# A change to a kernel

A Trainium2 kernel in raw Bass. Each change is traced through the code before it is run; then its result is given, and at the end why.

## The inputs

From the reference program:

~~~python
D_MODEL = 1024
BATCH = 1
SEQ = 128
DEPTH = 2
DEC_BATCH = 1
DEC_SEQ = 512
PAST_LEN = 256
GRID_W = 64
D_FF = 2816
FOUR_GROUPS = 4
FOUR_GROUP_DIM = 64
D_FOUR = FOUR_GROUPS * FOUR_GROUP_DIM
N_HEADS = 8
QK_NOPE = 64
QK_ROPE = 32
V_DIM = 64
Q_RANK = 384
KV_RANK = 256
N_BRANCH = 2
IN_W = D_FOUR + Q_RANK + KV_RANK + QK_ROPE + N_BRANCH * D_MODEL
N_MOD = 9
ROPE_BASE = 10000.0
EPS = 1e-6
Q_BLOCK = 128
kernel_name = "hybrid_fnet_mla_macaron_step"
_drawn_inputs = setup_inputs
def setup_inputs(seed: int = 0) -> dict:
    key = jax.random.key(seed)
    ks = iter(jax.random.split(key, 40))
    def nrm(shape, scale=1.0):
        return jax.random.normal(next(ks), shape, jnp.float32) * scale
    def gain(shape):
        return 1.0 + 0.05 * jax.random.normal(next(ks), shape, jnp.float32)
    L, D = DEPTH, D_MODEL
    return {
        "x_prompt": nrm((BATCH, SEQ, D)),
        "x_sample": nrm((DEC_BATCH, DEC_SEQ, D)),
        "cache_ckv": nrm((DEC_BATCH, DEPTH, PAST_LEN, KV_RANK)),
        "cache_krope": nrm((DEC_BATCH, DEPTH, PAST_LEN, QK_ROPE)),
        "c": nrm((DEC_BATCH, D)),
        "c_ctx": nrm((D,)),
        "w_mod": nrm((L, D, N_MOD * D), 0.5 * D ** -0.5),
        "b_mod": nrm((L, N_MOD * D), 0.01),
        "norm_ffn1": gain((L, D)),
        "w_ffn1_gate": nrm((L, D, D_FF), D ** -0.5),
        "w_ffn1_up": nrm((L, D, D_FF), D ** -0.5),
        "w_ffn1_down": nrm((L, D_FF, D), D_FF ** -0.5),
        "norm_mix": gain((L, D)),
        "w_in": nrm((L, D, IN_W), D ** -0.5),
        "w_four": nrm((L, D_FOUR, D), D_FOUR ** -0.5),
        "q_norm": gain((L, Q_RANK)),
        "w_uq": nrm((L, Q_RANK, N_HEADS * (QK_NOPE + QK_ROPE)), Q_RANK ** -0.5),
        "kv_norm": gain((L, KV_RANK)),
        "w_ukv": nrm((L, KV_RANK, N_HEADS * (QK_NOPE + V_DIM)), KV_RANK ** -0.5),
        "w_attn_proj": nrm((L, N_HEADS * V_DIM, D), (N_HEADS * V_DIM) ** -0.5),
        "w_out": nrm((L, D, D), D ** -0.5),
        "norm_ffn2": gain((L, D)),
        "w_ffn2_gate": nrm((L, D, D_FF), D ** -0.5),
        "w_ffn2_up": nrm((L, D, D_FF), D ** -0.5),
        "w_ffn2_down": nrm((L, D_FF, D), D_FF ** -0.5),
        "final_norm": gain((D,)),
    }
def setup_inputs(seed=0):
    import zlib
    import numpy as np
    out = dict(_drawn_inputs(seed))
    spreads = {}
    factors = {'cache_ckv': 7.291,
     'cache_krope': 8.0,
     'b_mod': 3.78,
     'norm_ffn1': 5.409,
     'q_norm': 8.0,
     'norm_ffn2': 5.074}
    for name, (base, spread) in spreads.items():
        noise = np.random.default_rng([zlib.crc32(name.encode()), seed]).standard_normal(out[name].shape)
        drawn = base * np.exp(spread * noise) if base else spread * noise
        out[name] = __import__('jax').numpy.asarray(drawn.astype(out[name].dtype))
    for name, factor in factors.items():
        out[name] = (out[name] * factor).astype(out[name].dtype)
    return out
~~~

## The kernel

This version passes the check below. Parts that the changes do not touch are left out, as marked.

~~~python
import numpy as np
import concourse.bass as bass
from concourse import mybir
from concourse.alu_op_type import AluOpType as ALU
from contextlib import ExitStack
F32 = mybir.dt.float32
F32R = mybir.dt.float32r
ACT = mybir.ActivationFunctionType
AX = mybir.AxisListType
P = 128
DEPTH = 2
D = 1024
KT = D // P
D_FF = 2816
FH = D_FF // P // 2
SAMPLE, PROMPT, PAST = 512, 128, 256
T = SAMPLE + PROMPT
# ... lines 18 to 20 left out
PRO = S2
STEP = S2 + PROMPT
TOK = [0, P, STEP, STEP + P, PRO]
KEYS = T + PAST
GRID_W = 64
HEADS, NOPE, ROPE, VD = 8, 64, 32, 64
QK = NOPE + ROPE
Q_RANK, KV_RANK = 384, 256
QT, CT = Q_RANK // P, KV_RANK // P
D_FOUR, FD = 256, 64
FT = D_FOUR // P
OT = HEADS * VD // P
EPS = 1e-6
SCALE = float(QK) ** -0.5
N_MOD = 9
MOD_BATCHES, MOD_COLS = 6, 384
# ... lines 37 to 39 left out
IN_W = KT * P
CHAN_W = 2 * P
PDFT_W = 2 * P
SDFT_W = 2 * SAMPLE
HEAD_W = QT * P + CT * (NOPE + VD)
MERGE_W = (2 * KT + OT + FT) * P // 2
OUT_W = KT * P
SLOT = DOWN_W
FFN_PAIRS = 2 * (FH + KT // 2)
# ... lines 49 to 51 left out
CREDIT = 2
UPD = 5 * KT
START = 1
XUPD0 = KT
# ... lines 56 to 64 stand in the diff
def two(v):
    return bass.AP(v.tensor, v.offset, [v.ap[0], (STEP, 2), (1, S2)])
def pro(v):
    return v[:, PRO:PRO + PROMPT]
def groups(*views):
    return [(0, [two(v) for v in views]), (1, [pro(v) for v in views])]
def build(nc, i, o):
    ctx = ExitStack()
    with ctx:
        def sb(name, shape, dt=F32, where=ctx):
            return where.enter_context(nc.sbuf_tensor(name, shape, dt))
        def sem(name):
            return ctx.enter_context(nc.semaphore(name))
# ... lines 78 to 80 left out
        w_hi = [sb(f"w_hi{s}", [P, SLOT], F32R) for s in range(2)]
        w_lo = [sb(f"w_lo{s}", [P, SLOT], F32R) for s in range(2)]
        tmp = sb("tmp", [P, 6 * T])
        sq, std, ta, tb, lat_std, acc = [tmp[:, n * T:(n + 1) * T] for n in range(6)]
        rstd = sb("rstd", [P, T])[:]
# ... lines 86 to 91 stand in the diff
        bmod = sb("bmod", [P, DEPTH, N_MOD * KT])
        gains = sb("gains", [P, DEPTH * 3 + 1, KT])
        lat_gain = sb("lat_gain", [P, DEPTH, QT + CT])
        mod = sb("mod", [P, 2, N_MOD * KT])
# ... lines 96 to 102 stand in the diff
        with ExitStack() as ffn:
            a_hi, a_lo = sb("a_hi", [P, FH, T], F32R, ffn), sb("a_lo", [P, FH, T], F32R, ffn)
            wm = [sb(f"wm{s}", [P, MB], F32, ffn) for s in range(2)]
# ... lines 106 to 109 left out
        with ExitStack() as mix:
            fr_hi, fr_lo = sb("fr_hi", [P, FT, T], F32R, mix), sb("fr_lo", [P, FT, T], F32R, mix)
            with ExitStack() as fin:
                fourier_in = [sb(f"fourier_in{c}", [P, T], F32, fin)[:] for c in range(FT)]
            with ExitStack() as four:
                uv_hi = sb("uv_hi", [P, UNITS, 2 * FT * P], F32R, four)
                uv_lo = sb("uv_lo", [P, UNITS, 2 * FT * P], F32R, four)
# ... lines 117 to 136 left out
        q32 = tmp[:, 2 * SAMPLE:2 * SAMPLE + T]
# ... lines 138 to 146 left out
        ps = ctx.enter_context(nc.psum_tensor("ps", [P, 8 * 512], F32))
        def bank(b, n0=0, n1=512):
            return ps[:, b * 512 + n0:b * 512 + n1]
        def pair(j):
            return ps[:, j * 1024 + 512 - HALF:j * 1024 + 512 + HALF]
        def pairb(j):
            return ps[:, j * 1024 + 512 - HALF:j * 1024 + 512 - HALF + TB]
        def shifts(j, p0=0):
            return ps[p0:P, j * 1024 + 512 + HALF:j * 1024 + 512 - HALF + TB]
# ... lines 156 to 160 left out
        s_chunk = sem("chunk_used")
# ... lines 162 to 164 left out
        s_modacc = sem("mod_products_added")
        s_modmm, s_modrow, s_modt, s_mod = sem("mod_rows_summed"), sem("mod_rows_copied"), \
# ... lines 167 to 173 stand in the diff
        s_hhi, s_hlo, s_bhi, s_blo = sem("h_hi_ready"), sem("h_ready"), sem("shift_hi_ready"), sem("shift_ready")
        s_gsc, s_usc, s_latsc = sem("gate_scaled"), sem("up_scaled"), sem("latent_scaled")
# ... lines 176 to 180 left out
        s_lrstd, s_latn, s_nhi, s_nlo = sem("latent_rstd"), sem("latent_normed"), \
# ... lines 182 to 186 left out
        s_chan, s_uvhi, s_uvlo = sem("channel_dft"), sem("uv_hi"), sem("uv_ready")
        s_frhi, s_frlo = sem("fourier_hi"), sem("fourier_ready")
        s_qmm, s_q32, s_rot = sem("q_product"), sem("q_copied"), sem("q_rotate_step")
        s_qhi, s_qlo, s_khi, s_klo = sem("q_hi_ready"), sem("q_ready"), sem("k_hi_ready"), sem("k_ready")
        s_vt, s_vmm, s_v = sem("values_copied"), sem("values_turned"), sem("values_ready")
        s_s, s_max, s_nmhi, s_nmlo = sem("rough_scores_ready"), sem("row_maximum"), \
            sem("maximum_hi"), sem("maximum_ready")
# ... lines 194 to 201 left out
        s_out, s_y = sem("outputs_written"), sem("y_ready")
# ... lines 203 to 206 left out
        def _(sp):
# ... lines 208 to 225 left out
            for l in range(0, DEPTH):
                base = l * LAYER_PAIRS
                ffn_chunks(l, 0, base)
                mixp = base + FFN_PAIRS
                def mixer_load(n, src):
                    load(mixp + n // 2, n % 2, MIX_WIDTHS[n], src)
                for n, tile in enumerate(IN_ORDER):
# ... lines 233 to 241 stand in the diff
                    for s in range(2):
                        load(mixp + MERGE_P + t, s, MERGE_W, i["w_merge"][l, t, s])
                for t in range(0, KT // 2):
                    for s in range(2):
                        load(mixp + OUT_P + t, s, OUT_W, i["w_out"][l, t * 2 + s])
                ffn_chunks(l, 1, mixp + MIX_PAIRS)
            for k in range(KT):
                sp.wait_ge(s_y, k + 1)
                sp.dma_start(o["y"][:, k], x[:, k, :]).then_inc(s_out, 16)
            sp.wait_ge(s_out, 16 * (2 * DEPTH + KT))
        @block.gpsimd
        def _(pool):
            pool.sem_inc(s_split, CREDIT)
            pool.sem_inc(s_rot, START)
            nc.gpsimd.memset(ones[:], 1.0).then_inc(s_fill, 1)
            nc.gpsimd.memset(eps[:], EPS).then_inc(s_fill, 1)
            nc.gpsimd.memset(cond[:], 0.0).then_inc(s_fill, 1)
            nc.gpsimd.memset(ident[:], 0.0).then_inc(s_fill, 1)
# ... lines 260 to 265 left out
            def rotate(hd):
                pool.wait_ge(s_q32, hd + 1)
                nc.gpsimd.tensor_tensor(rot[NOPE:QK], q32[QK:P], rope_tab[QK:P, :], ALU.mult).then_inc(s_rot, 1)
                pool.wait_ge(s_rot, hd * 3 + 1 + START)
                nc.gpsimd.tensor_tensor(q32[NOPE:QK], q32[NOPE:QK], rope_tab[NOPE:QK, :], ALU.mult).then_inc(s_rot, 1)
                pool.wait_ge(s_rot, hd * 3 + 2 + START)
                nc.gpsimd.tensor_tensor(q32[NOPE:QK], q32[NOPE:QK], rot[NOPE:QK], ALU.add).then_inc(s_rot, 1)
# ... lines 273 to 275 left out
        def _(pe):
            pe.sem_inc(s_chunk, CREDIT)
            pe.sem_inc(s_wmused, CREDIT)
            for started in (s_modmm, s_modt):
                pe.sem_inc(started, START)
            def product(outs, whi, wlo, xhi, xlo, first, last):
                for n, (out, v) in enumerate(zip(outs, xhi)):
                    nc.tensor.matmul(out, whi, v, start=first, stop=False)
                for out, v in zip(outs, xlo):
                    nc.tensor.matmul(out, whi, v, start=False, stop=False)
                for out, v in zip(outs, xhi):
                    mm = nc.tensor.matmul(out, wlo, v, start=False, stop=last)
                return mm
            def w_tile(s, n):
                return w_hi[s][:, n * P:(n + 1) * P], w_lo[s][:, n * P:(n + 1) * P]
            def dense(out, s, tiles, xhi, xlo, before=None, first=True, last=True):
                for n, (wt, k) in enumerate(tiles):
                    if before:
                        before(k)
                    mm = product(halves(out), *w_tile(s, wt), halves(xhi[:, k, :]), halves(xlo[:, k, :]),
                                 first and n == 0, last and n == len(tiles) - 1)
                return mm
            def chunk(p, s):
                pe.wait_ge(s_split, p * 2 + s + 1 + CREDIT)
            def norm_sum(nn):
                pe.wait_ge(s_acc, (nn + 1) * (KT + 1))
                for n in range(2):
                    mm = nc.tensor.matmul(halves(pair(3))[n], ones[:], halves(acc)[n], start=True, stop=True)
                mm.then_inc(s_sum, 1)
# ... lines 305 to 308 left out
            def mod_step(e, k):
# ... lines 310 to 313 left out
                for j in range(4):
                    mm = nc.tensor.matmul(bank(4)[32 * j:32 * j + 32, 0:MOD_COLS], cond[:, k, :],
                                          wm_start[n][:, j * MOD_COLS:(j + 1) * MOD_COLS],
                                          start=(k == 0), stop=(k == KT - 1))
                mm.then_inc(s_wmused, 1)
            def mod_sum(e):
                pe.wait_ge(s_modacc, (e - 1) * (KT + 1) + CREDIT)
                pe.wait_ge(s_modrow, e + START)
                for g in range(2):
                    for j in range(4):
                        mm = nc.tensor.matmul(bank(4)[32 * j:32 * j + 32, 0:MOD_COLS], pick[:, g, :],
                                              mod_acc[:, g, j * MOD_COLS:(j + 1) * MOD_COLS],
                                              start=(g == 0), stop=(g == 1))
                mm.then_inc(s_modmm, 1)
            def mod_turn(e):
                pe.wait_ge(s_modrow, e + 1 + START)
                pe.wait_ge(s_mod, e + START)
                for b in range(MOD_COLS // P):
                    mm = nc.tensor.transpose(bank(5)[:, b * P:(b + 1) * P], mod_row[:, b * P:(b + 1) * P], ident[:])
                mm.then_inc(s_modt, 1)
            def ffn_step(l, f, base, nn, hidden_mods, down_mods):
                every = [(k, k) for k in range(KT)]
                for half in range(2):
                    up = base + half * (FH + KT // 2)
                    g0 = (l * 2 + f) * 2 * FH + half * FH
                    def hidden_tile(t, first):
# ... lines 340 to 346 left out
                        dense(pairb(0), 0, every, h_hi, h_lo,
                              (lambda k: arriving(nn, k)) if first and not half else None).then_inc(s_chunk, 1)
# ... lines 349 to 352 left out
                        dense(pairb(1), 1, every, h_hi, h_lo).then_inc(s_chunk, 1)
# ... lines 354 to 361 left out
                    def down_tile(p, s, tile, mods=None):
# ... lines 363 to 370 left out
                        dense(pair(s), s, [(k, k) for k in range(FH)], a_hi, a_lo, before).then_inc(s_chunk, 1)
# ... lines 372 to 379 left out
            def mixer_step(l, mixp, nn):
                c0, hd0 = 2 * mixp, l * HEADS
                def mixer_chunk(n):
                    chunk(mixp + n // 2, n % 2)
                for n in range(8):
                    mixer_chunk(n)
# ... lines 386 to 390 left out
                    dense(pairb(n % 2), n % 2, [(k, k) for k in range(KT)], h_hi, h_lo,
                          (lambda k: arriving(nn, k)) if n == 0 else None).then_inc(s_chunk, 1)
                    if n in (QT, QT + CT):
                        pe.wait_ge(s_lacc, l * 3 + (2 if n == QT else 3))
                        for m in range(2):
                            mm = nc.tensor.matmul(halves(pair(2 + n // 5))[m], ones[:], halves(lat_acc)[m],
# ... lines 397 to 406 stand in the diff
                pe.wait_ge(s_flo, (l + 1) * FT)
                bd_hi, bd_lo = w_hi[1][:, 0:CHAN_W], w_lo[1][:, 0:CHAN_W]
                for t in range(UNITS):
                    if t == 3:
                        pe.wait_ge(s_q32, hd0 + 1)
                    if t == 4:
                        pe.wait_ge(s_uvlo, l * UNITS + 1)
                    for c in range(FT):
                        tok = slice(TOK[t], TOK[t] + P)
# ... lines 416 to 443 stand in the diff
                rough(hd0, 2, 0)
                rough(hd0, 3, 0)
# ... lines 446 to 451 stand in the diff
                    attend(l, h, mixp)
                pe.wait_ge(s_exp, (hd0 + HEADS) * 7)
                for m in range(0, KT):
                    n0 = l * KT + m
                    def gate_f():
                        chunk(mixp + MERGE_P + m, 0)
                        pe.wait_ge(s_sgf, n0 + START)
                        dense(pairb(0), 0, [(k, k) for k in range(KT)], h_hi, h_lo).then_inc(s_gf, 1)
                    def attn_out():
                        pe.wait_ge(s_p2, n0 + START)
                        pe.wait_ge(s_olo, (l + 1) * OT)
                        dense(pair(1), 0, [(KT + k, k) for k in range(3)], ot_hi, ot_lo, last=False).then_inc(s_chunk, 1)
                        chunk(mixp + MERGE_P + m, 1)
# ... lines 465 to 477 left out
                    dense(pair(3), 1, [(KT + 1 + k, k) for k in range(FT)], fr_hi, fr_lo).then_inc(s_chunk, 1)
                upd0 = XUPD0 + l * UPD + 2 * KT
                for t in range(0, KT // 2):
                    for s in range(2):
                        chunk(mixp + OUT_P + t, s)
                        pe.wait_ge(s_xupd, upd0 + t * 2 + s - 1)
                        pe.wait_ge(s_p2 if s else s_sgf, (l + 1) * KT + START)
                        dense(pair(s), s, [(k, k) for k in range(KT)], m_hi, m_lo,
                              lambda k: pe.wait_ge(s_mlo, l * KT + k + 1 + START)).then_inc(s_chunk, 1)
# ... lines 487 to 493 stand in the diff
            def keys_values(s):
                n1 = KEYS // 2
                for c in range(CT):
                    mm = product([bank(5 + n, 0, n1) for n in range(2)], *w_tile(s, QT + c),
                                 [cn_hi[:, c, n * n1:(n + 1) * n1] for n in range(2)],
                                 [cn_lo[:, c, n * n1:(n + 1) * n1] for n in range(2)], c == 0, c == CT - 1)
                mm.then_inc(s_chunk, 1)
            def turn_values(hd):
                pe.wait_ge(s_vt, hd + 1)
                pe.wait_ge(s_q32, hd + 1)
                for n, col in enumerate(TOK[0:4] + [T, T + P, PRO]):
                    mm = nc.tensor.transpose(bank(4, n * VD, (n + 1) * VD), vt[NOPE:P, col:col + P], ident[NOPE:P, NOPE:P])
                mm.then_inc(s_vmm, 1)
            def rough(hd, u, even_bank):
# ... lines 508 to 513 left out
                else:
                    pe.wait_ge(s_max, hd * UNITS + u - 1)
                qh, kh = q_hi[hd % 2][0:QK, TOK[u]:TOK[u] + P], k_hi[hd % 2]
                b = 5 if u % 2 else even_bank
                if u < 4:
                    nc.tensor.matmul(bank(b), qh, two(kh[0:QK, :]), start=True, stop=True)
                    mm = nc.tensor.matmul(bank(b + 1, 0, PAST), qh, kh[0:QK, T:KEYS], start=True, stop=True)
                else:
                    mm = nc.tensor.matmul(bank(b, 0, P), qh, kh[0:QK, PRO:PRO + P], start=True, stop=True)
# ... lines 523 to 530 stand in the diff
                hd, following = l * HEADS + h, h + 1 < HEADS
                t0, b = hd * 7, hd % 2
                c1 = head_chunk(h + 1)
                key_cols = TOK[0:4] + [T, T + P, PRO]
                def scores(j):
                    if j == 0:
                        pe.wait_ge(s_rowc, hd + 1)
                        pe.wait_ge(s_qlo, hd + 1)
                        if h == 1:
                            pe.wait_ge(s_k1lo, l + 1)
# ... lines 541 to 546 stand in the diff
                    out = bank(j % 2) if j < 6 else bank(j % 2, 0, P)
                    of = two if j < 6 else pro
                    product([out], k_hi[b][0:QK + 2, keys], k_lo[b][0:QK + 2, keys], [of(q_hi[b][0:QK + 2])],
                            [of(q_lo[b][0:QK + 2])], True, True).then_inc(s_st, 1)
                def values(j):
                    if j == 0:
                        pe.wait_ge(s_v, hd + 1)
                        pe.wait_ge(s_o32, hd)
                        if h == 0:
                            pe.wait_ge(s_frlo, (l + 1) * 3)
                    pe.wait_ge(s_exp, t0 + j + 1)
                    out, v_in = (bank(7), ex[j % 2]) if j < 6 else (bank(1 if following else 3, 0, P), ex[j % 2][:, 0:P])
                    nc.tensor.matmul(out, vals[b][:, j, :], v_in, start=j in (0, 6), stop=j in (5, 6)).then_inc(s_pv, 1)
# ... lines 560 to 567 stand in the diff
                values(0)
                scores(2)
                values(1)
                scores(3)
                if following:
# ... lines 573 to 576 left out
                if following:
# ... lines 578 to 599 left out
            pe.wait_ge(s_cond, 1)
# ... lines 601 to 612 left out
        def _(act):
            for started in (s_modrow, s_silu, s_sgf, s_sga):
                act.sem_inc(started, START)
            def weight_hi(g):
                if g >= TOTAL:
                    return
                s, w = g % 2, WIDTHS[g]
                act.wait_ge(s_raw[s], (g // 2 + 1) * 16)
                act.wait_ge(s_chunk, g + 1)
                nc.scalar.activation(w_hi[s][:, 0:w], raw[s][:, 0:w], ACT.Copy).then_inc(s_whi, 1)
# ... lines 623 to 626 left out
            def mod_copy(e, first=False):
                if first:
                    act.wait_ge(s_wmused, (e + 1) * KT + CREDIT)
# ... lines 630 to 632 left out
                nc.scalar.activation(mod_row[:], bank(4, 0, MOD_COLS), ACT.Copy).then_inc(s_modrow, 1)
            def rms(nn):
                act.wait_ge(s_sum, nn + 1)
                nc.scalar.activation(std, pair(3), ACT.Sqrt, scale=1.0 / D, bias=eps[:, 0:1]).then_inc(s_std, 1)
            def split_shift(nn, j):
                act.wait_ge(s_coef, nn + 1)
                nc.scalar.activation(h_hi[:, :, T:TB], mod[:, :, 3 * j * KT:(3 * j + 1) * KT].rearrange("p g k -> p k g"),
                                     ACT.Copy).then_inc(s_bhi, 1)
# ... lines 641 to 650 left out
            def ffn_step(l, f, base, nn, hidden_mods, down_mods):
                for half in range(2):
# ... lines 653 to 656 left out
                    def hidden_tile(t):
# ... lines 658 to 664 left out
                        nc.scalar.activation(a_hi[:, bass.ds(t, 1), :], prod, ACT.Copy).then_inc(s_ahi, 1)
# ... lines 666 to 688 left out
            def mixer_step(l, mixp, nn):
                rms(nn)
                c0, hd0, n5 = 2 * mixp, l * HEADS, l * (QT + CT)
                act.wait_ge(s_chunk, used(mixp, 0))
# ... lines 693 to 704 left out
                def square(n):
# ... lines 706 to 708 left out
                    nc.scalar.activation(lat_acc if n in (0, QT) else lat_sq, lat[:, n, :], ACT.Square).then_inc(s_lsq, 1)
                def root(nsum, width):
                    act.wait_ge(s_lsum, l * 2 + nsum + 1)
                    if nsum:
                        act.wait_ge(s_latn, n5 + QT)
                    else:
                        act.wait_ge(s_pastlo, (l + 1) * 2)
                    nc.scalar.activation(lat_std, pair(2 + nsum), ACT.Sqrt, scale=1.0 / width,
                                         bias=eps[:, 0:1]).then_inc(s_lstd, 1)
                def latent_hi(t):
                    act.wait_ge(s_latn, n5 + t + 1)
                    hi = qn_hi[:, t, :] if t < QT else cn_hi[:, t - QT, 0:T]
                    nc.scalar.activation(hi, lat[:, t, :], ACT.Copy).then_inc(s_nhi, 1)
# ... lines 722 to 726 left out
                nc.scalar.activation(cn_hi[:, :, T:KEYS], past_c, ACT.Copy).then_inc(s_pasthi, 1)
                nc.scalar.activation(k0_hi[QK:QK + 2, :], ones[QK:QK + 2, 0:1].to_broadcast([2, KEYS]), ACT.Copy)
                nc.scalar.activation(k0_hi[NOPE:QK, T:KEYS], past_k[NOPE:QK, :], ACT.Copy).then_inc(s_pasthi, 1)
# ... lines 730 to 736 left out
                for t in range(QT):
                    latent_hi(t)
                copied(5)
# ... lines 740 to 745 stand in the diff
                for t in range(QT, QT + CT):
                    latent_hi(t)
                act.dma_start(o["ckv"][l], lat[:, QT:QT + CT, PRO:PRO + PROMPT]).then_inc(s_out, 16)
# ... lines 749 to 782 stand in the diff
                for m in range(0, KT):
                    n0 = l * KT + m
                    for scaled, buf, b, ready in ((s_gfsc, sgf, bias_a, s_sgf), (s_gasc, sga, bias_b, s_sga)):
# ... lines 786 to 789 left out
                        if scaled is s_gfsc:
                            weight_hi(2 * (mixp + MERGE_P + m) + 2)
                    weight_hi(2 * (mixp + MERGE_P + m) + 3)
                    act.wait_ge(s_m, n0 + 1)
                    nc.scalar.activation(m_hi[:, bass.ds(m, 1), :], p1, ACT.Copy).then_inc(s_mhi, 1)
                split_shift(nn + 1, 2)
                upd0 = XUPD0 + l * UPD + 2 * KT
                for k in range(0, KT):
                    weight_hi(2 * (mixp + OUT_P) + k + 2)
                    prepare(nn + 1, k, upd0 + k + 1)
# ... lines 800 to 808 stand in the diff
                nc.scalar.activation(q_hi[hd % 2][0:QK, :], q32[0:QK], ACT.Copy).then_inc(s_qhi, 1)
            def keys(hd, mixp, n):
                def both(v):
                    return v.rearrange("p (a n) -> p a n", a=2)
                act.wait_ge(s_chunk, 2 * mixp + n + 1 + CREDIT)
                act.wait_ge(s_st, (hd - 1) * 7 if hd else 0)
                kv = both(ps[:, 5 * 512:7 * 512])[:, :, 0:KEYS // 2]
                nc.scalar.activation(both(k_hi[hd % 2][0:NOPE, :]), kv[0:NOPE], ACT.Copy).then_inc(s_khi, 1)
            def values_copy(hd):
                act.wait_ge(s_vmm, hd)
                for n in range(2):
                    ins = nc.scalar.activation(vt[NOPE:P, n * KEYS // 2:(n + 1) * KEYS // 2],
                                               bank(5 + n, 0, KEYS // 2)[NOPE:P], ACT.Copy)
                ins.then_inc(s_vt, 1)
            def values(hd):
# ... lines 824 to 826 left out
                nc.scalar.activation(vals[hd % 2][:, :, c:c + VD], bank(4, 0, 7 * VD).rearrange("p (a n) -> p a n", a=7),
                                     ACT.Copy).then_inc(s_v, 1)
            def maximum_hi(hd):
                act.wait_ge(s_max, (hd + 1) * UNITS)
                act.wait_ge(s_row, hd)
                nc.scalar.activation(nm2[:, :, 0], nmx[:], ACT.Copy).then_inc(s_nmhi, 1)
            def maximum_copy(hd):
                act.wait_ge(s_row, hd + 1)
                nc.scalar.activation(q_hi[hd % 2][QK:QK + 2, :], ps[0:2, 5 * 512:5 * 512 + T], ACT.Copy).then_inc(s_rowc, 1)
            def o_copy(hd):
# ... lines 837 to 840 left out
                for dst, rows in ((o32, o_rows), (sums, s_rows)):
                    nc.scalar.activation(two(dst[o_rows]), bank(7)[rows].rearrange("p (a n) -> p a n", a=2), ACT.Copy)
                    ins = nc.scalar.activation(pro(dst[o_rows]), bank(1 if (hd + 1) % HEADS else 3, 0, P)[rows], ACT.Copy)
                ins.then_inc(s_o32, 1)
            def o_hi(l, t):
                act.wait_ge(s_on, l * OT + t + 1)
                nc.scalar.activation(ot_hi[:, t, :], o32[:], ACT.Copy).then_inc(s_ohi, 1)
            def attend(l, h, mixp):
                hd, following = l * HEADS + h, h + 1 < HEADS
                t0 = hd * 7
                def exponent(j):
# ... lines 852 to 854 left out
                    nc.scalar.activation(ex[j % 2][:, 0:n], bank(j % 2, 0, n), ACT.Exp).then_inc(s_exp, 1)
                if following:
# ... lines 857 to 862 stand in the diff
                exponent(3)
                if following:
# ... lines 865 to 871 stand in the diff
                exponent(5)
# ... lines 873 to 880 stand in the diff
                    act.wait_ge(s_condin, 16)
                    act.wait_ge(s_fill, 8)
                    nc.scalar.activation(cond[:, :, 0:2], cond_in[:], ACT.Silu).then_inc(s_cond, 1)
# ... lines 884 to 889 stand in the diff
                nc.scalar.activation(sq, x[:, k, :], ACT.Square).then_inc(s_sq, 1)
            for g in range(2):
                weight_hi(g)
# ... lines 893 to 907 left out
        def _(dve):
# ... lines 909 to 911 left out
            dve.sem_inc(s_modacc, CREDIT)
            tt, stt = nc.vector.tensor_tensor, nc.vector.scalar_tensor_tensor
            def weight_lo(g):
                if g >= TOTAL:
                    return
                s, w = g % 2, WIDTHS[g]
                dve.wait_ge(s_whi, g + 1)
                tt(w_lo[s][:, 0:w], raw[s][:, 0:w], w_hi[s][:, 0:w].bitcast(F32), ALU.subtract).then_inc(s_split, 1)
# ... lines 920 to 942 left out
            def mod_step(e, k, s):
                dve.wait_ge(s_wm[s], ((e - 2) * (KT // 2) + 1 + k[1]) * 16)
                dve.wait_ge(s_modacc, (e - 2) * (KT + 1) + 1 + k[0] + CREDIT)
# ... lines 946 to 949 left out
            def mod_add(e, lb, b):
                dve.wait_ge(s_modt, e + 1 + START)
                cols = bank(5, 0, MOD_COLS).rearrange("p (b j r) -> p j b r", b=MOD_COLS // P, j=4)
# ... lines 953 to 976 left out
            def ffn_step(l, f, base, nn, hidden_mods, down_mods):
                j = 2 * f
                for half in range(2):
# ... lines 980 to 1021 left out
                    for t in range(0, 2):
                        for m in range(4):
# ... lines 1024 to 1026 left out
                            dve.wait_ge(s_chunk, used(up + FH + t * 2 + m // 2, m % 2))
# ... lines 1028 to 1034 left out
            def lo_of(out, whole, hi):
                return tt(out, whole, hi.bitcast(F32), ALU.subtract)
            def mixer_step(l, mixp, nn):
                n5, c0, hd0 = l * (QT + CT), 2 * mixp, l * HEADS
                def scale(n):
                    dve.wait_ge(s_chunk, c0 + n + 1 + CREDIT)
                    dst = lat[:, n, :] if n < 5 else kr32 if n == 5 else fourier_in[n - 6]
                    p0 = NOPE if n == 5 else 0
                    dve.wait_ge(s_rstd, nn + 1)
                    nc.vector.tensor_copy((bias_a, bias_b)[n % 2][p0:P], shifts(n % 2, p0))
                    tt(dst[p0:P], pair(n % 2)[p0:P], rstd[p0:P], ALU.mult).then_inc(s_latsc, 1)
                    weight_lo(c0 + n + 2)
# ... lines 1047 to 1049 left out
                def latent_inverse(nsum):
                    dve.wait_ge(s_lstd, l * 2 + nsum + 1)
                    for n in range(2):
                        ins = nc.vector.reciprocal(halves(lat_std)[n], halves(lat_std)[n])
                    ins.then_inc(s_lrstd, 1)
                def latent_scale(t):
                    dve.wait_ge(s_lrstd, l * 2 + (1 if t < QT else 2))
                    stt(out=lat[:, t, :], in0=lat[:, t, :], scalar=lat_gain[:, bass.ds(l, 1), t],
                        in1=lat_std, op0=ALU.mult, op1=ALU.mult).then_inc(s_latn, 1)
                def latent_lo(t):
                    dve.wait_ge(s_latn, n5 + t + 1)
                    dve.wait_ge(s_nhi, n5 + t + 1)
                    hi, lo = (qn_hi[:, t, :], qn_lo[:, t, :]) if t < QT else \
                        (cn_hi[:, t - QT, 0:T], cn_lo[:, t - QT, 0:T])
                    lo_of(lo, lat[:, t, :], hi).then_inc(s_nlo, 1)
# ... lines 1065 to 1071 left out
                def uv(t):
                    dve.wait_ge(s_uvhi, l * UNITS + t + 1)
                    lo_of(uv_lo[:, t, :], bank(t % 4), uv_hi[:, t, :]).then_inc(s_uvlo, 1)
                inverse(nn)
                scale(0)
                scale(1)
                add(1)
                scale(2)
                dve.wait_ge(s_pasthi, (l + 1) * 2)
                lo_of(cn_lo[:, :, T:KEYS], past_c, cn_hi[:, :, T:KEYS]).then_inc(s_pastlo, 1)
                nothing(k0_lo[QK:QK + 2, :], KEYS)
                lo_of(k0_lo[NOPE:QK, T:KEYS], past_k[NOPE:QK, :], k0_hi[NOPE:QK, T:KEYS]).then_inc(s_pastlo, 1)
                add(2)
                scale(3)
                latent_inverse(0)
                scale(4)
# ... lines 1088 to 1119 stand in the diff
                    c = (1 - s) * VD
                    nc.vector.memset(vals[s][:, :, c:c + VD], 1.0)
                dve.wait_ge(s_k1hi, l + 1)
                nc.vector.tensor_copy(k1_lo[NOPE:QK + 2, :], k0_lo[NOPE:QK + 2, :].bitcast(F32)).then_inc(s_k1lo, 1)
# ... lines 1124 to 1154 stand in the diff
                    dve.wait_ge(s_mlo, n0 + START)
                    nc.vector.tensor_copy(bias_a[:], shifts(0))
                    tt(sgf, pair(0), rstd, ALU.mult).then_inc(s_gfsc, 1)
                    weight_lo(2 * (mixp + MERGE_P + m) + 2)
# ... lines 1159 to 1164 left out
                    dve.wait_ge(s_chunk, used(mixp + MERGE_P + m, 1))
# ... lines 1166 to 1173 left out
                    lo_of(m_lo[:, bass.ds(m, 1), :][:, 0, :], p1, m_hi[:, bass.ds(m, 1), :][:, 0, :]).then_inc(s_mlo, 1)
                clear_acc(nn + 1)
                coefficients(nn + 1, 2, l * MOD_BATCHES + 6)
                for t in range(0, KT // 2):
                    for s in range(2):
                        k = t * 2 + s
                        dve.wait_ge(s_chunk, used(mixp + OUT_P + t, s))
# ... lines 1181 to 1191 left out
            def split_queries(hd):
                dve.wait_ge(s_qhi, hd + 1)
                if hd % HEADS < 2:
                    nothing(q_lo[hd % 2][QK:QK + 2, :], T)
                lo_of(q_lo[hd % 2][0:QK, :], q32[0:QK], q_hi[hd % 2][0:QK, :]).then_inc(s_qlo, 1)
            def maximum(hd, u):
                b = 5 if u % 2 else 2 if hd % HEADS else 0
                n = SAMPLE + PAST if u < 4 else P
                dve.wait_ge(s_s, hd * UNITS + u + 1)
                nc.vector.tensor_reduce(nmx[:, u:u + 1], ps[:, b * 512:b * 512 + n], AX.X,
                                        ALU.max, negate=True).then_inc(s_max, 1)
            def maximum_lo(hd):
                dve.wait_ge(s_max, (hd + 1) * UNITS)
                dve.wait_ge(s_nmhi, hd + 1)
                lo_of(nm2[:, :, 1], nmx[:], nm2[:, :, 0]).then_inc(s_nmlo, 1)
            def o_norm(l, t):
                dve.wait_ge(s_o32, (l * OT + t + 1) * 2)
                for n in range(2):
                    ins = nc.vector.reciprocal(halves(sums)[n], halves(sums)[n])
# ... lines 1211 to 1216 stand in the diff
            nc.vector.memset(acc, 0.0).then_inc(s_acc, 1)
            dve.wait_ge(s_x, 16)
            for k in range(KT):
                add_square(0, k)
            for g in range(2):
                weight_lo(g)
# ... lines 1223 to 1305 left out
def kernel(**inputs):
# ... lines 1307 to 1314 left out
    for name, shape in shapes.items():
        outs[name] = nc.dram_tensor(f"out_{name}", shape, F32, kind="ExternalOutput").ap()
# ... lines 1317 to 1324 left out
~~~

## The check

Each version is built for the chip and then run in the instruction-level simulator with its race detector on. The run must end, and the outputs must be finite and agree with the reference within bounds. A version can fail by a data race, a semaphore race, a deadlock, NaN or inf, wrong values, a read of memory that it has not written, or a refusal by the build. The simulator fills memory that was never written with NaN and refuses most reads of bytes that still belong to an earlier tile.

## Change 1, to the kernel above

~~~diff
--- before.py
+++ after.py
@@ -56,9 +56,9 @@
 UNITS = 5
 TOTAL = 2 * DEPTH * LAYER_PAIRS
 FFN_WIDTHS = (2 * FH * [UP_W] + KT * [DOWN_W]) * 2
-HEAD0_C, CHAN_C, PROMPT_C, SEQ_C, HEADS_C = 8, 9, 10, 11, 14
+HEAD0_C, CHAN_C, SEQ_C, PROMPT_C, HEADS_C = 8, 9, 10, 14, 14
 IN_ORDER = [2, 3, 4, 5, 6, 7, 0, 1]
-MIX_WIDTHS = 8 * [IN_W] + [HEAD_W, CHAN_W, PDFT_W] + 4 * [SDFT_W] + (HEADS - 1) * [HEAD_W] + 2 * KT * [MERGE_W] + KT * [OUT_W]
+MIX_WIDTHS = 8 * [IN_W] + [HEAD_W, CHAN_W] + 4 * [SDFT_W] + [PDFT_W] + (HEADS - 1) * [HEAD_W] + 2 * KT * [MERGE_W] + KT * [OUT_W]
 WIDTHS = (FFN_WIDTHS + MIX_WIDTHS + FFN_WIDTHS) * DEPTH
 def head_chunk(h):
     return HEADS_C + h if h else HEAD0_C
@@ -86,6 +86,7 @@
         rope_tab = sb("rope_tab", [P, T])
         ones = sb("ones", [P, P])
         ident = sb("ident", [P, P])
+        ident_r = sb("ident_r", [P, P], F32R)
         cond = sb("cond", [P, KT, 32])
         pick = sb("pick", [P, 2, 32])
         cond_in = sb("cond_in", [P, KT, 2])
@@ -96,7 +97,7 @@
         scale_a = sb("scale_a", [P, 2, KT])
         half_g = sb("half_g", [P, 2, KT])
         mod_row = sb("mod_row", [P, MOD_COLS])
-        eps = sb("eps", [P, 1])
+        eps, first_exp = sb("eps", [P, 1]), sb("first_exp", [P, 1])
         bias_a, bias_b = sb("bias_a", [P, 2]), sb("bias_b", [P, 2])
         nmx = sb("nmx", [P, UNITS])
         nm2 = sb("nm2", [P, UNITS, 2], F32R)
@@ -167,7 +168,7 @@
             sem("mod_transposed"), sem("mod_ready")
         s_condin = sem("conditioning_loaded")
         s_const, s_fill, s_x = sem("constants_loaded"), sem("constants_filled"), sem("x_loaded")
-        s_cond = sem("cond_ready")
+        s_cond, s_identr = sem("cond_ready"), sem("rounded_identity_ready")
         s_xupd, s_sq, s_acc = sem("x_updated"), sem("square_ready"), sem("squares_added")
         s_sum, s_std, s_rstd = sem("squares_summed"), sem("std_ready"), sem("rstd_ready")
         s_coef, s_half = sem("coefficients_ready"), sem("half_gates_ready")
@@ -233,9 +234,9 @@
                     mixer_load(n, i["w_in"][l, tile])
                 mixer_load(HEAD0_C, i["w_head"][l, 0])
                 mixer_load(CHAN_C, i["dft_chan"])
-                mixer_load(PROMPT_C, i["dft_prompt"])
                 for t in range(4):
                     mixer_load(SEQ_C + t, i["dft_sample"][t])
+                mixer_load(PROMPT_C, i["dft_prompt"])
                 for h in range(1, HEADS):
                     mixer_load(head_chunk(h), i["w_head"][l, h])
                 for t in range(0, KT):
@@ -397,10 +398,11 @@
                                                   start=True, stop=True)
                         mm.then_inc(s_lsum, 1)
                 mixer_chunk(HEAD0_C)
-                pe.wait_ge(s_nlo, (l + 1) * (QT + CT))
+                pe.wait_ge(s_nlo, l * (QT + CT) + QT)
                 queries(hd0, 0, False)
                 pe.wait_ge(s_latsc, (l + 1) * 8)
                 queries(hd0, 0, True)
+                pe.wait_ge(s_nlo, (l + 1) * (QT + CT))
                 pe.wait_ge(s_pastlo, (l + 1) * 2)
                 keys_values(0)
                 mixer_chunk(CHAN_C)
@@ -416,28 +418,22 @@
                         mm = product([bank(t % 4, c * CHAN_W, (c + 1) * CHAN_W)], f_hi[:, c, tok], f_lo[:, c, tok],
                                      [bd_hi], [bd_lo], True, True)
                     mm.then_inc(s_chan if t < 4 else s_chunk, 1)
-                mixer_chunk(PROMPT_C)
-                pe.wait_ge(s_uvlo, (l + 1) * UNITS)
-                for c in range(FT):
-                    for n in range(2):
-                        st = slice((2 * c + n) * P, (2 * c + n + 1) * P)
-                        mm = product([bank(7, c * P, (c + 1) * P)], uv_hi[:, 4, st], uv_lo[:, 4, st],
-                                     [w_hi[0][:, n * P:(n + 1) * P]], [w_lo[0][:, n * P:(n + 1) * P]], n == 0, n == 1)
-                mm.then_inc(s_chunk, 1)
                 def sequence(t):
                     mixer_chunk(SEQ_C + t)
+                    pe.wait_ge(s_uvlo, l * UNITS + (UNITS if t else 4))
                     s = (SEQ_C + t) % 2
                     for c in range(FT):
                         for n in range(2):
                             st = slice((2 * c + n) * P, (2 * c + n + 1) * P)
                             mv = slice(n * SAMPLE, (n + 1) * SAMPLE)
-                            mm = product([bank(2 + c)], uv_hi[:, t, st], uv_lo[:, t, st],
+                            mm = product([bank(7 if c else 2)], uv_hi[:, t, st], uv_lo[:, t, st],
                                          [w_hi[s][:, mv]], [w_lo[s][:, mv]],
                                          t == 0 and n == 0, t == 3 and n == 1)
                     mm.then_inc(s_chunk, 1)
+                sequence(0)
                 pe.wait_ge(s_krhi, l + 1)
+                pe.wait_ge(s_uvlo, (l + 1) * UNITS)
                 rough(hd0, 0, 0)
-                sequence(0)
                 turn_values(hd0)
                 rough(hd0, 1, 0)
                 sequence(1)
@@ -446,6 +442,13 @@
                 sequence(2)
                 rough(hd0, 4, 0)
                 sequence(3)
+                mixer_chunk(PROMPT_C)
+                for c in range(FT):
+                    for n in range(2):
+                        st = slice((2 * c + n) * P, (2 * c + n + 1) * P)
+                        mm = product([bank(1, c * P, (c + 1) * P)], uv_hi[:, 4, st], uv_lo[:, 4, st],
+                                     [w_hi[0][:, n * P:(n + 1) * P]], [w_lo[0][:, n * P:(n + 1) * P]], n == 0, n == 1)
+                mm.then_inc(s_chunk, 1)
                 maximum_rows(hd0)
                 pe.wait_ge(s_krlo, l + 1)
                 for h in range(HEADS):
@@ -487,7 +490,7 @@
             def queries(hd, s, tail):
                 if hd % HEADS and not tail:
                     pe.wait_ge(s_v, hd)
-                out, cols = (bank(3, 256, 384), slice(512, T)) if tail else (bank(4), slice(0, 512))
+                out, cols = (bank(3, 256, 512), slice(384, T)) if tail else (bank(4, 0, 384), slice(0, 384))
                 for k in range(QT):
                     mm = product([out], *w_tile(s, k), [qn_hi[:, k, cols]], [qn_lo[:, k, cols]], k == 0, k == QT - 1)
                 mm.then_inc(s_qmm, 1)
@@ -523,8 +526,9 @@
                 mm.then_inc(s_s, 1)
             def maximum_rows(hd):
                 pe.wait_ge(s_nmlo, hd + 1)
+                pe.wait_ge(s_identr, 1)
                 for u in range(UNITS):
-                    mm = nc.tensor.matmul(ps[0:2, 5 * 512 + TOK[u]:5 * 512 + TOK[u] + P], nm2[:, u, :].bitcast(F32), ident[:],
+                    mm = nc.tensor.matmul(ps[0:2, 5 * 512 + TOK[u]:5 * 512 + TOK[u] + P], nm2[:, u, :], ident_r[:],
                                           start=True, stop=True)
                 mm.then_inc(s_row, 1)
             def attend(l, h, mixp):
@@ -541,6 +545,8 @@
                         pe.wait_ge(s_exp, t0)
                     if j == 1:
                         pe.wait_ge(s_o32, hd)
+                        if h == 0:
+                            pe.wait_ge(s_frlo, (l + 1) * 3)
                     if j >= 2:
                         pe.wait_ge(s_exp, t0 + j - 1)
                     keys = slice(key_cols[j], key_cols[j] + P)
@@ -560,8 +566,6 @@
                 if following:
                     mixer_chunk_of(mixp, c1)
                     queries(hd + 1, c1 % 2, False)
-                    if h == 0:
-                        pe.wait_ge(s_frlo, (l + 1) * 3)
                     queries(hd + 1, c1 % 2, True)
                 scores(0)
                 scores(1)
@@ -740,6 +744,7 @@
                 act.wait_ge(s_lat, l * 8 + 6)
                 act.dma_start(o["krope"][l], kr32[NOPE:QK, PRO:PRO + PROMPT]).then_inc(s_out, 16)
                 root(1, KV_RANK)
+                nc.scalar.activation(first_exp[:], eps[:], ACT.Exp)
                 act.wait_ge(s_kr, (l + 1) * 3)
                 nc.scalar.activation(k0_hi[NOPE:QK, 0:T], kr_cos[NOPE:QK], ACT.Copy).then_inc(s_krhi, 1)
                 copied(6)
@@ -749,34 +754,34 @@
                 copied(7)
                 queries(hd0)
                 keys(hd0, mixp, HEAD0_C)
-                weight_hi(c0 + PROMPT_C)
+                weight_hi(c0 + SEQ_C)
                 for t in range(UNITS):
+                    if t == 4:
+                        act.wait_ge(s_out, (l + 1) * 32)
+                        split_queries(hd0)
+                        weight_hi(c0 + SEQ_C + 1)
                     if t < 4:
                         act.wait_ge(s_chan, l * 4 + t + 1)
                     else:
                         act.wait_ge(s_chunk, c0 + CHAN_C + 1 + CREDIT)
                     nc.scalar.activation(uv_hi[:, t, :], bank(t % 4), ACT.Copy).then_inc(s_uvhi, 1)
-                weight_hi(c0 + SEQ_C)
-                act.wait_ge(s_out, (l + 1) * 32)
-                split_queries(hd0)
-                weight_hi(c0 + SEQ_C + 1)
                 values_copy(hd0)
                 nc.scalar.activation(k1_hi[NOPE:QK + 2, :], k0_hi[NOPE:QK + 2, :].bitcast(F32), ACT.Copy).then_inc(s_k1hi, 1)
                 weight_hi(c0 + SEQ_C + 2)
                 values(hd0)
+                weight_hi(c0 + SEQ_C + 3)
+                weight_hi(c0 + PROMPT_C)
+                maximum_hi(hd0)
+                weight_hi(c0 + head_chunk(1))
+                act.wait_ge(s_chunk, c0 + SEQ_C + 3 + 1 + CREDIT)
+                for c in range(FT):
+                    nc.scalar.activation(two(fr_hi[:, c, :]), bank(7 if c else 2).rearrange("p (a n) -> p a n", a=2),
+                                         ACT.Copy).then_inc(s_frhi, 1)
                 act.wait_ge(s_chunk, c0 + PROMPT_C + 1 + CREDIT)
                 nc.scalar.activation(fr_hi[:, :, PRO:PRO + PROMPT],
-                                     bank(7, 0, FT * P).rearrange("p (c n) -> p c n", c=FT),
+                                     bank(1, 0, FT * P).rearrange("p (c n) -> p c n", c=FT),
                                      ACT.Copy).then_inc(s_frhi, 1)
-                weight_hi(c0 + SEQ_C + 3)
-                weight_hi(c0 + head_chunk(1))
-                maximum_hi(hd0)
                 maximum_copy(hd0)
-                act.wait_ge(s_chunk, c0 + SEQ_C + 3 + 1 + CREDIT)
-                for c in range(FT):
-                    nc.scalar.activation(two(fr_hi[:, c, :]), bank(2 + c).rearrange("p (a n) -> p a n", a=2),
-                                         ACT.Copy).then_inc(s_frhi, 1)
-                weight_hi(c0 + head_chunk(2))
                 for h in range(HEADS):
                     attend(l, h, mixp)
                 o_hi(l, OT - 1)
@@ -800,9 +805,9 @@
             def queries(hd):
                 act.wait_ge(s_qlo, hd)
                 act.wait_ge(s_qmm, hd * 2 + 1)
-                nc.scalar.activation(q32[:, 0:512], bank(4), ACT.Copy, scale=SCALE)
+                nc.scalar.activation(q32[:, 0:384], bank(4, 0, 384), ACT.Copy, scale=SCALE)
                 act.wait_ge(s_qmm, hd * 2 + 2)
-                nc.scalar.activation(q32[:, 512:T], bank(3, 256, 384), ACT.Copy, scale=SCALE).then_inc(s_q32, 1)
+                nc.scalar.activation(q32[:, 384:T], bank(3, 256, 512), ACT.Copy, scale=SCALE).then_inc(s_q32, 1)
             def split_queries(hd):
                 act.wait_ge(s_rot, (hd + 1) * 3 + START)
                 act.wait_ge(s_st, (hd - 1) * 7 if hd else 0)
@@ -857,6 +862,7 @@
                     queries(hd + 1)
                 exponent(0)
                 exponent(1)
+                weight_hi(2 * mixp + HEADS_C + h + 2)
                 exponent(2)
                 if h and h % 2 == 0:
                     o_hi(l, h // 2 - 1)
@@ -865,7 +871,6 @@
                     split_queries(hd + 1)
                     keys(hd + 1, mixp, head_chunk(h + 1))
                     values_copy(hd + 1)
-                    weight_hi(2 * mixp + head_chunk(h + 1) + 2)
                 exponent(4)
                 if following:
                     values(hd + 1)
@@ -873,8 +878,10 @@
                 exponent(6)
                 if following:
                     maximum_hi(hd + 1)
+                if h == HEADS - 2:
+                    maximum_copy(hd + 1)
                 o_copy(hd)
-                if following:
+                if h < HEADS - 2:
                     maximum_copy(hd + 1)
             for n in range(2 * KT):
                 if n == KT:
@@ -884,6 +891,7 @@
                 if n == 2 * KT - 2:
                     act.wait_ge(s_wmused, CREDIT + 1)
                 act.dma_start(wm_start[n][:], i["w_mod"][0, n // KT, n % KT]).then_inc(s_start[n], 16)
+            nc.scalar.activation(ident_r[:], ident[:], ACT.Copy).then_inc(s_identr, 1)
             act.wait_ge(s_x, 16)
             for k in range(KT):
                 act.wait_ge(s_acc, k + 1)
@@ -1088,32 +1096,33 @@
                 for t in range(QT):
                     latent_scale(t)
                 add(4)
+                latent_lo(0)
+                latent_lo(1)
                 scale(5)
+                latent_lo(2)
                 dve.wait_ge(s_lat, l * 8 + 6)
                 tt(kr_sin[NOPE:QK], kr32[QK:P], rope_tab[QK:P, :], ALU.mult).then_inc(s_kr, 1)
                 tt(kr_cos[NOPE:QK], kr32[NOPE:QK], rope_tab[NOPE:QK, :], ALU.mult).then_inc(s_kr, 1)
+                latent_inverse(1)
+                for t in range(QT, QT + CT):
+                    latent_scale(t)
                 dve.wait_ge(s_kr, l * 3 + 2)
                 tt(kr_cos[NOPE:QK], kr_cos[NOPE:QK], kr_sin[NOPE:QK], ALU.add).then_inc(s_kr, 1)
-                for t in range(QT):
-                    latent_lo(t)
-                latent_inverse(1)
                 scale(6)
                 for t in range(QT, QT + CT):
-                    latent_scale(t)
+                    latent_lo(t)
                 dve.wait_ge(s_kr, (l + 1) * 3)
                 dve.wait_ge(s_krhi, l + 1)
                 lo_of(k0_lo[NOPE:QK, 0:T], kr_cos[NOPE:QK], k0_hi[NOPE:QK, 0:T]).then_inc(s_krlo, 1)
+                scale(7)
                 fourier_lo(0)
-                for t in range(QT, QT + CT):
-                    latent_lo(t)
-                scale(7)
                 fourier_lo(1)
-                weight_lo(c0 + PROMPT_C)
-                for t in range(UNITS):
+                weight_lo(c0 + SEQ_C)
+                for t in range(4):
                     uv(t)
-                weight_lo(c0 + SEQ_C)
                 split_keys(hd0)
                 weight_lo(c0 + SEQ_C + 1)
+                uv(4)
                 maximum(hd0, 0)
                 dve.wait_ge(s_out, (l + 1) * 32)
                 for s in range(2):
@@ -1124,31 +1133,34 @@
                 weight_lo(c0 + SEQ_C + 2)
                 maximum(hd0, 1)
                 maximum(hd0, 2)
+                split_queries(hd0)
                 weight_lo(c0 + SEQ_C + 3)
                 maximum(hd0, 3)
                 maximum(hd0, 4)
-                dve.wait_ge(s_frhi, l * 3 + 1)
-                lo_of(fr_lo[:, :, PRO:PRO + PROMPT], bank(7, 0, FT * P).rearrange("p (c n) -> p c n", c=FT),
+                weight_lo(c0 + PROMPT_C)
+                maximum_lo(hd0)
+                weight_lo(c0 + head_chunk(1))
+                for c in range(FT):
+                    dve.wait_ge(s_frhi, l * 3 + 1 + c)
+                    lo_of(two(fr_lo[:, c, :]), bank(7 if c else 2).rearrange("p (a n) -> p a n", a=2),
+                          two(fr_hi[:, c, :])).then_inc(s_frlo, 1)
+                dve.wait_ge(s_frhi, l * 3 + 3)
+                lo_of(fr_lo[:, :, PRO:PRO + PROMPT], bank(1, 0, FT * P).rearrange("p (c n) -> p c n", c=FT),
                       fr_hi[:, :, PRO:PRO + PROMPT]).then_inc(s_frlo, 1)
-                weight_lo(c0 + head_chunk(1))
-                maximum_lo(hd0)
-                split_queries(hd0)
-                for c in range(FT):
-                    dve.wait_ge(s_frhi, l * 3 + 2 + c)
-                    lo_of(two(fr_lo[:, c, :]), bank(2 + c).rearrange("p (a n) -> p a n", a=2),
-                          two(fr_hi[:, c, :])).then_inc(s_frlo, 1)
-                weight_lo(c0 + head_chunk(2))
                 for h in range(HEADS):
                     if h and h % 2 == 0:
                         o_norm(l, h // 2 - 1)
+                    weight_lo(c0 + HEADS_C + h + 2)
+                    if h and h % 2 == 0:
+                        o_lo(l, h // 2 - 1)
                     if h + 1 < HEADS:
                         split_queries(hd0 + h + 1)
                         split_keys(hd0 + h + 1)
-                        weight_lo(c0 + head_chunk(h + 1) + 2)
                         for u in range(UNITS):
                             maximum(hd0 + h + 1, u)
                         maximum_lo(hd0 + h + 1)
                 o_norm(l, OT - 1)
+                o_lo(l, OT - 1)
                 for m in range(0, KT):
                     n0 = l * KT + m
                     dve.wait_ge(s_gf, n0 + 1)
@@ -1211,6 +1223,7 @@
                 ins.then_inc(s_rinv, 1)
                 dve.wait_ge(s_rinv, l * OT + t + 1)
                 tt(o32[:], o32[:], sums, ALU.mult).then_inc(s_on, 1)
+            def o_lo(l, t):
                 dve.wait_ge(s_on, l * OT + t + 1)
                 dve.wait_ge(s_ohi, l * OT + t + 1)
                 lo_of(ot_lo[:, t, :], o32[:], ot_hi[:, t, :]).then_inc(s_olo, 1)
~~~

### Trace

1. Hunks in order.
- Constants: SEQ_C becomes 10..13, PROMPT_C 14; MIX_WIDTHS follows.
- New SBUF: `ident_r` (512 B per partition), `first_exp` (4 B). New semaphore `s_identr`.
- SP loads: dft_prompt after the four dft_sample.
- PE mixer: the first query product waits for 3 `s_nlo`; the prompt DFT moves last and to bank 1; sequence goes to banks 2 and 7, with a new `s_uvlo` wait; `sequence(0)` precedes `rough(hd0, 0, 0)`.
- PE queries: 384/256 split over bank 4 and bank 3. `maximum_rows` runs in F32R. The `s_frlo` wait moves to scores j == 1.
- ACT: `first_exp`; split_queries, weight_hi and the fr copies reordered; weight_hi inside attend; maximum_copy before o_copy at h = 6; `ident_r` written.
- DVE: latent, kr, uv and weight_lo reordered; `o_lo` split from `o_norm`.

2. Chunk numbering. Widths give 8 IN, 8 HEAD, 9 CHAN, 10-13 SDFT, 14 PDFT, 15-21 HEAD. SP loads in that order. Slot is n % 2: CHAN in slot 1 matches `w_hi[1]`, prompt 14 in slot 0 matches `w_hi[0]`, sequence computes its own s. ACT issues 10, 11, 12, 13, 14, 15, then `HEADS_C + h + 2` = 16..23 for h = 0..7; merge starts at 22 and its m = 0 issues 24. DVE's weight_lo list is the same. No chunk is skipped or doubled.

3. Does any weight_hi wait on a later product? `act.wait_ge(s_chunk, g + 1)` with CREDIT 2 means chunk g-2 is used. 10 needs keys_values; 11 (at t == 4) needs the t = 4 channel product, which needs only `s_uvlo` 1; 12 needs sequence(0); 13 sequence(1); 14 sequence(2); 15 sequence(3); 16 the prompt. In attend, 16+h needs head h's chunk, consumed in attend(h-1). At h = 7, 23 needs chunk 21, consumed at h = 6.

4. Can the three queues close a cycle around uv? PE: channel 0..4, sequence(0) (`s_uvlo` 4, chunk 10), rough 0 (`s_uvlo` 5). ACT: uv_hi 0..3, split_queries, weight_hi 11, uv_hi 4. DVE: weight_lo 10, uv 0..3, split_keys, weight_lo 11, uv(4), maximum 0. DVE's weight_lo 11 needs ACT's 11, which needs the t = 4 product; that needs uv(0), already done. Next, weight_lo 12 follows sequence(0), maximum 2 needs rough 2 after sequence(1) with chunk 11 split, weight_lo 14 follows sequence(2), and `maximum_lo` needs maximum_hi, issued after weight_hi 14. These all advance.

5. DVE's earlier part. latent_lo(0) needs `s_nhi`; ACT runs its three latent_hi before `copied(5)`, and those need only latent_scale 0..2, already issued. latent_inverse(1) needs ACT's root(1), which precedes `act.wait_ge(s_kr, (l + 1) * 3)`; the third kr add follows the inverse. root(1) needs PE's second latent sum, fed by add(4). latent_lo(3), (4) follow scale(6), and ACT's latent_hi follows copied(6). The bodies of copied, fourier_lo and square are left out. No printed cycle exists.

6. First queries at `s_nlo` = 3. Bank 4 held pair(2), read by root(0); latent_lo comes after latent_scale, which waits `s_lrstd`, which follows `s_lstd`, so the read is over. qn_hi/lo 0..2 are complete. The tail in bank 3, columns 256..512, overlaps pairb(1), which reaches column 322; `pe.wait_ge(s_latsc, (l + 1) * 8)` covers scale(7). keys_values still gets all five `s_nlo`, so pair(2) and pair(3) are drained before banks 5 and 6 are written. q32's two copies cover 0:384 and 384:640.

7. Banks 2 and 7 in sequence. Four uv reads by DVE (each after ACT's) free banks 0..3 by `s_uvlo` 4. Bank 7 last held pair(3), read by root(1), ordered before keys_values. The accumulation groups run over four sequence calls: rough uses 0, 1, 5, 6 and turn_values 4, so no start clears banks 2 or 7. The Trainium skill's PSUM page says a first matmul clears bits across the whole bank, and here no second group opens in either.

8. Prompt DFT in bank 1. rough 0 and 2 put the past scores in bank 1. Is maximum 2 finished? rough 4 earlier on PE waits `s_max` ≥ hd*5 + 3, so maxima 0..2 are done; rough 4 writes only bank 0. The two column groups in bank 1 are sequential, c = 0 complete before c = 1 starts. uv 4 is final: `s_uvlo` 5 was waited.

9. Fourier reads against attention. ACT takes banks 2 and 7 after chunk 13, then bank 1 after chunk 14; DVE follows each by `s_frhi` l*3 + 1, + 2, + 3, so the two never share a bank. s_frlo rises three per layer. scores(1) writes bank 1 after s_frlo ≥ (l+1)*3; values(0) into bank 7 has the same wait; rough of head 1 in banks 2 and 3 comes later on PE. Removing the wait before the tail query leaves bank 3, no longer used by sequence; uv(3) has been read. That removal is covered.

10. Bank 3 for later heads: rough even-u uses bank 3 columns 0..256, the tail 256..512, so no bytes overlap. DVE's maximum 2 of the previous rough is done because rough 4 waited `s_max`.

11. attend. weight_hi(16) follows exponent(1); scores(1) at h = 0 needs `s_frlo`, which DVE raised before its own weight_lo(16). At even h DVE runs o_norm, weight_lo, o_lo; ACT runs weight_hi, exponent(2), o_hi; o_hi needs only `s_on`. After the loop, `o_hi(l, OT - 1)` pairs with o_norm then o_lo. maximum_copy: once for head 0, h = 0..5 after o_copy, h = 6 before; eight per layer. At h = 6 it waits for maximum_rows, whose `s_nmlo` does not depend on o_copy(6) in printed lines; PE's exact place for maximum_rows is left out.

12. New operands. ident_r is written by ACT after `s_fill` 8 and read after `s_identr`; the lines making ident's diagonal are left out. nm2 is already F32R, so both matmul sides match, and 1.0 is exact. first_exp reads eps, has no reader, and is written by one queue. Added space is about 0.5 KiB; the total cannot be formed.

13. ACT's split_queries now precedes the end of the t = 4 channel product. Could q_hi overlay f_hi? Its allocation is left out; the printed guard `act.wait_ge(s_out, (l + 1) * 32)` is kept ahead of it. DVE's split_queries stays behind its own `s_out` wait, and head 0's q_lo was previously written while `sequence(3)` could still run, so it likely does not lie on uv. No printed line shows an overlap.

14. Weighing: nothing printed fails. The riskiest new access is the prompt product into bank 1, closed by rough 4's `pe.wait_ge(s_max, hd * UNITS + u - 1)` before it and by the s_frlo wait in scores(1) after it. What remains is unseen aliasing around q_hi. The forecast is a pass.

Verdict before the run: it passes the check (chance of passing: 79 in 100).

### Result

The version passed the check. It also gave the right result on a Trainium2 chip.

## Why change 1 passed

A near version failed with a data race:

~~~text
PsumBankConflict: PSUM bank conflict (core 0): PE WRITE(ps) and the earlier Activation READ(ps) both use PSUM bank 0, partitions 0-31, and nothing orders them: the earlier instruction is Activation instruction #292 and engine PE is only synchronized with Activation instructions through #290.
Prior Instruction I-21789 : ACT Activation wait:S[chunk_used]>=72 out=[dt.float32r@uv_hi_set+2048:[[2560, 128], [1, 512]]] in=[dt.float32@ps_set:[[4096, 128], [1, 512]], 0, 1, 0] func=ActivationFunctionType.Copy  update:S[uv_hi]++1
[cut]
~~~

From that version to this one:

~~~diff
--- before.py
+++ after.py
@@ -433,4 +433,5 @@
                 sequence(0)
                 pe.wait_ge(s_krhi, l + 1)
+                pe.wait_ge(s_uvlo, (l + 1) * UNITS)
                 rough(hd0, 0, 0)
                 turn_values(hd0)
~~~

The channel DFT writes `bank(t % 4, c * CHAN_W, (c + 1) * CHAN_W)`, so unit 4 reuses bank 0. `rough(hd0, 0, 0)` then writes banks 0 and 1. `sequence(0)` in front of it waits only for `l * UNITS + 4` on `s_uvlo`, which covers units 0 to 3, and `s_krhi` comes earlier in ACT's program than unit 4's copy. The added line `pe.wait_ge(s_uvlo, (l + 1) * UNITS)` closes this: DVE's `uv(4)` reads bank 0 and increments `s_uvlo` only after waiting for `s_uvhi`, so both reads are finished.

The near version lacks exactly that line. Its message names PE writing bank 0 against an ACT read that stores to `uv_hi_set+2048`. Each unit holds 512 elements, so 2048 is unit 4, read from offset 0 of `ps`, bank 0. The message does not name the PE instruction; the first `rough` is the likely writer, since it follows the missing wait.

The deciding rule is the PSUM page's, and the message agrees: two engines must not use one bank in the same quadrant without an order between them.

The trace in hindsight. The forecast was right. Step 4 sets down the deciding wait, "rough 0 (`s_uvlo` 5)", but tests it only for a cycle; step 8 notes that 5 was waited. No step names unit 4's read of bank 0 as the risk.

Step 7 is false at "free banks 0..3 by `s_uvlo` 4": units 0 to 3 are read by then, but unit 4 is in bank 0 again, which is free at 5. Its finding for banks 2 and 7 stands. Step 14 puts the greatest risk in bank 1; the near run failed in bank 0.

Steps 5, 11, 12 and 13 rest partly on left-out lines. The pass settles the doubt about q_hi's overlay for this run, and the order of `maximum_rows`.

To carry over. When PE work is moved ahead of other work and PSUM banks are assigned modulo a count, find the last unit that wraps onto each bank, and check that the awaited count covers that unit's reads by both engines.
